# A change to a kernel

A Trainium2 kernel in Tile. Each change is traced through the code before it is run; then its result is given, and at the end why.

## The inputs

From the reference program:

~~~python
D_MODEL = 1024
BATCH = 1
SEQ = 1024
DEPTH = 2
DEC_BATCH = 8
DEC_SEQ = 16
PAST_LEN = 256
CHUNK = 64
Q_BLOCK = 128
D_POOL = D_MODEL // 2
POOL_WINDOWS = (2, 4, 8, 16)
N_POOL_GROUPS = 4
POOL_GROUP = D_POOL // N_POOL_GROUPS
POOL_HIST = max(POOL_WINDOWS) - 1
N_HEADS = 8
HEAD_DIM = 64
QK_DIM = 2 * HEAD_DIM
V_DIM = 2 * HEAD_DIM
Q_WIDTH = N_HEADS * QK_DIM
D_ATT = N_HEADS * V_DIM
ROPE_THETA = 10000.0
LN_EPS = 1e-5
RMS_EPS = 1e-5
ALPHA = (2 * DEPTH) ** 0.25
BETA = (8 * DEPTH) ** -0.25
IN_WIDTHS = (D_POOL, D_POOL, Q_WIDTH, Q_WIDTH, D_ATT, D_ATT, D_MODEL, D_MODEL)
IN_SPLITS = tuple(int(s) for s in np.cumsum(IN_WIDTHS)[:-1])
D_IN = sum(IN_WIDTHS)
kernel_name = "pool_diffattn_deepnorm_stream_step"
_drawn_inputs = setup_inputs
def setup_inputs(seed: int = 0) -> dict:
    key = jax.random.key(seed)
    ks = jax.random.split(key, 20)
    f32 = jnp.float32
    nrm = lambda k, shp: jax.random.normal(k, shp, f32)
    return {
        'x_prompt': nrm(ks[0], (BATCH, SEQ, D_MODEL)),
        'x_sample': nrm(ks[1], (DEC_BATCH, DEC_SEQ, D_MODEL)),
        'cache_k': nrm(ks[2], (DEPTH, DEC_BATCH, PAST_LEN, N_HEADS, QK_DIM)),
        'cache_v': nrm(ks[3], (DEPTH, DEC_BATCH, PAST_LEN, N_HEADS, V_DIM)),
        'state_pool': nrm(ks[4], (DEPTH, DEC_BATCH, POOL_HIST, D_POOL)),
        'ln_in_g': 1.0 + 0.02 * nrm(ks[5], (D_MODEL,)),
        'ln_in_b': 0.02 * nrm(ks[6], (D_MODEL,)),
        'w_in': nrm(ks[7], (DEPTH, D_MODEL, D_IN)) * D_MODEL ** -0.5,
        'w_pool': nrm(ks[8], (DEPTH, N_POOL_GROUPS, POOL_GROUP, POOL_GROUP)) * POOL_GROUP ** -0.5,
        'pool_scale': 1.0 + 0.02 * nrm(ks[9], (DEPTH, D_POOL)),
        'lambda_qk': 0.1 * nrm(ks[10], (DEPTH, 4, HEAD_DIM)),
        'subln_w': 1.0 + 0.02 * nrm(ks[11], (DEPTH, V_DIM)),
        'w_a': nrm(ks[12], (DEPTH, D_POOL, D_MODEL)) * (D_POOL ** -0.5) * BETA,
        'w_b': nrm(ks[13], (DEPTH, D_ATT, D_MODEL)) * (D_ATT ** -0.5) * BETA,
        'w_o': nrm(ks[14], (DEPTH, D_MODEL, D_MODEL)) * (D_MODEL ** -0.5) * BETA,
        'ln_g': 1.0 + 0.02 * nrm(ks[15], (DEPTH, D_MODEL)),
        'ln_b': 0.02 * nrm(ks[16], (DEPTH, D_MODEL)),
    }
def setup_inputs(seed=0):
    import zlib
    import numpy as np
    out = dict(_drawn_inputs(seed))
    spreads = {}
    factors = {'state_pool': 4.568,
     'ln_in_g': 2.679,
     'pool_scale': 23.392,
     'lambda_qk': 8.0,
     'subln_w': 54.395,
     'ln_in_b': 3.227}
    for name, (base, spread) in spreads.items():
        noise = np.random.default_rng([zlib.crc32(name.encode()), seed]).standard_normal(out[name].shape)
        drawn = base * np.exp(spread * noise) if base else spread * noise
        out[name] = __import__('jax').numpy.asarray(drawn.astype(out[name].dtype))
    for name, factor in factors.items():
        out[name] = (out[name] * factor).astype(out[name].dtype)
    return out
~~~

## The kernel

This version passes the check below. Parts that the changes do not touch are left out, as marked.

~~~python
import math
from contextlib import ExitStack
import numpy as np
import concourse.bass as bass
import concourse.tile as tile
from concourse import mybir
from concourse.masks import make_identity
from concourse._compat import with_exitstack
F32 = mybir.dt.float32
F32R = mybir.dt.float32r
AF = mybir.ActivationFunctionType
ALU = mybir.AluOpType
AX = mybir.AxisListType
P = 128
D = 1024
SEQ = 1024
DEPTH = 2
DB = 8
DS = 16
PAST = 256
T = SEQ + DB * DS
NT = T // P
NG = 3
GW = T // NG
H = 8
KD = D // P
HIST = 15
WINDOWS = (2, 4, 8, 16)
LN_EPS = 1e-5
RMS_EPS = 1e-5
ALPHA = (2 * DEPTH) ** 0.25
NEG = -1.0e30
# ... lines 33 to 38 stand in the diff
    nc = tc.nc
    V, S, G, PE = nc.vector, nc.scalar, nc.gpsimd, nc.tensor
    dma = nc.sync.dma_start
    const = ctx.enter_context(tc.tile_pool(name="const", bufs=1))
    small = ctx.enter_context(tc.tile_pool(name="small", bufs=3))
    xp = ctx.enter_context(tc.tile_pool(name="xp", bufs=1))
    wp = ctx.enter_context(tc.tile_pool(name="wp", bufs=1))
    dram = ctx.enter_context(tc.tile_pool(name="dram", bufs=1, space=bass.MemoryType.DRAM))
    psum = ctx.enter_context(tc.tile_pool(name="psum", bufs=1, space=bass.MemoryType.PSUM))
    def dr(name, shape):
        return dram.tile(shape, F32, tag=name, name=name)
    def bank(tag):
        return psum.tile([P, 512], F32, tag=tag, name="ps_" + tag, bufs=2 if tag == "tr" else 1)
    turn = [0]
    def ps_any():
        turn[0] += 1
        return bank(("lin", "tr", "o", "tr")[turn[0] % 4])
    def ps_two():
        return psum.tile([P, 2, 512], F32, tag="two", name="ps_two", bufs=2)
    pending = []
    def later(n, fn):
        pending.append([n, fn])
    def tick():
        due = []
        for e in pending:
            e[0] -= 1
            if e[0] <= 0:
                due.append(e)
        for e in due:
            pending.remove(e)
            e[1]()
    def flush():
        while pending:
            pending.pop(0)[1]()
    ident = const.tile([P, P], F32, name="ident")
# ... lines 74 to 81 left out
    G.memset(azt, 0.0)
    plan = []
    for l in range(DEPTH):
        for i in range(16):
            plan.append((a["wt"][l, U_Q + 2 * (i // 4) + (i % 2) + (U_K - U_Q if i % 4 >= 2 else 0)], KD, P))
        for u in range(2):
            for i in range(4):
                plan.append((a["wv"][l, u, i], 2, 512))
        for g in range(4):
            plan.append((a["wt"][l, U_PX + g], KD, P))
            plan.append((a["wt"][l, U_PG + g], KD, P))
        for d in range(KD):
            plan.append((a["wt"][l, U_GA + d], KD, P))
# ... lines 95 to 100 stand in the diff
        for u in range(2):
            for i in range(4):
                plan.append((a["wo"][l, u, i], 2, 512))
    class Weights:
        def __init__(self):
            self.staged = {}
            self.ready = {}
            self.nload = 0
            self.nsplit = 0
# ... lines 110 to 115 stand in the diff
                st = wp.tile([P, 1024], F32, tag="ws", name="ws", bufs=NS)
                dma(st[:, :k * n], src)
# ... lines 118 to 131 stand in the diff
                self.ready[i] = (hi[:, :c].rearrange("p (k n) -> p k n", k=k),
                                 lo[:, :c].rearrange("p (k n) -> p k n", k=k))
                self.nsplit += 1
                later(1, lambda: self.load(len(plan)))
        def get(self):
            i = self.nget
            self.nget += 1
# ... lines 139 to 144 stand in the diff
        wh, wl = w
        for k in range(nk):
            yield lambda k=k: (
                PE.matmul(ps, wh[:, k, :], xh[:, k, :], start=(k == 0), stop=False),
                PE.matmul(ps, wh[:, k, :], xl[:, k, :], start=False, stop=False),
                PE.matmul(ps, wl[:, k, :], xh[:, k, :], start=False, stop=(k == nk - 1)))
    def tmm(*args, **kw):
        for f in tmm_steps(*args, **kw):
            f()
    def nmm(ps, pieces, lh, ll, kp=2):
        n = len(pieces)
        for i, (wh, wl) in enumerate(pieces):
            for j in range(kp):
                k = kp * i + j
                PE.matmul(ps, lh(k), wh[:, j, :], start=(k == 0), stop=False)
                PE.matmul(ps, lh(k), wl[:, j, :], start=False, stop=False)
                PE.matmul(ps, ll(k), wh[:, j, :], start=False, stop=(k == n * kp - 1))
    def x_slot(g, which):
        return xp.tile([P, KD, GW], F32R, tag=f"x{g}{which}", name=f"x{g}{which}")
    def to_T(xn, t, xT):
        g, o = divmod(t, 3)
        if xT[0][g] is None:
            xT[0][g] = x_slot(g, "h")
            xT[1][g] = x_slot(g, "l")
        ps = ps_two()
        for b in range(2):
            for j in range(4):
                k = 4 * b + j
                PE.transpose(ps[:, b, j * P:(j + 1) * P], xn[:, k * P:(k + 1) * P], ident)
            hi = xT[0][g][:, 4 * b:4 * b + 4, o * P:(o + 1) * P]
            lo = xT[1][g][:, 4 * b:4 * b + 4, o * P:(o + 1) * P]
            src = ps[:, b, :].rearrange("p (j t) -> p j t", j=4)
            S.copy(hi, src)
            V.tensor_tensor(out=lo, in0=src, in1=hi.bitcast(F32), op=ALU.subtract)
    def ln_scale(stats):
        mv = small.tile([P, 2], F32, tag="mv", name="mv")
        V.bn_aggr(out=mv, in_=stats)
        ve = small.tile([P, 1], F32, tag="ve", name="ve")
        V.tensor_scalar(out=ve, in0=mv[:, 1:2], scalar1=LN_EPS, scalar2=None, op0=ALU.add)
# ... lines 184 to 200 stand in the diff
        return t
    x_d = [dr("x_d0", [T, D]), dr("x_d1", [T, D])]
    ctx.enter_context(tc.manual_schedule())
    def open_a1a(l):
        c = ctx.enter_context(ExitStack())
        return c, c.enter_context(tc.tile_pool(name=f"a1a_{l}", bufs=1, reuse_waits="tile"))
# ... lines 207 to 227 stand in the diff
    dma(cmask, a["cmask"])
# ... lines 229 to 259 stand in the diff
        ap_ctx, ap = opened or open_a1a(l)
        opened = None
        cos = ap.tile([P, T], F32, name="cos")
        sin = ap.tile([P, T], F32, name="sin")
        def rope_chunk(hp, kind, w1, w2, g):
            sc = (0.125, 1.0)[kind]
            c0 = g * GW
            ps = ps_two()
            p1, p2 = ps[:, 0, :GW], ps[:, 1, :GW]
            tmm(p1, w1, xh[g], xl[g])
            tmm(p2, w2, xh[g], xl[g])
            cg, sg = cos[:, c0:c0 + GW], sin[:, c0:c0 + GW]
            tt = [ap.tile([P, GW], F32, tag=f"rt{j}", name=f"rt{j}", bufs=2) for j in range(4)]
            def evac():
                for j, (pp, cc) in enumerate(((p1, cg), (p1, sg), (p2, cg), (p2, sg))):
                    V.scalar_tensor_tensor(out=tt[j], in0=pp, scalar=sc, in1=cc, op0=ALU.mult, op1=ALU.mult)
                G.tensor_tensor(out=tt[0], in0=tt[0], in1=tt[3], op=ALU.subtract)
                G.tensor_tensor(out=tt[2], in0=tt[2], in1=tt[1], op=ALU.add)
                dst = q_d if kind == 0 else kT
# ... lines 279 to 281 left out
                later(1, store)
            return evac
        def rope_pair():
            return W.get()[1], W.get()[1]
        if l == 0:
            W.fill()
        pq, pk = rope_pair(), rope_pair()
        first = True
        for g, what in ((0, "qk"), (1, "qk"), (2, "qk")):
            if l == 0:
                entry_upto(3 * g + 2)
            if first:
                dma(cos, a["cos"])
                dma(sin, a["sin"])
                first = False
            for kind, pr in ((0, pq), (1, pk)):
                ev = rope_chunk(0, kind, *pr, g)
                if g == 2:
# ... lines 300 to 308 stand in the diff
                for g in range(NG):
                    ev = rope_chunk(hp, kind, *pr, g)
                    if g == 2:
                        W.free(2)
                    ev()
                    tick()
        for u in range(2):
            pieces = [W.get()[1] for _ in range(4)]
            for t in range(NT):
                g, o = divmod(t, 3)
                ps = ps_any()
                nmm(ps, pieces, lambda k: xh[g][:, k, o * P:(o + 1) * P],
                    lambda k: xl[g][:, k, o * P:(o + 1) * P])
                if t == NT - 1:
                    W.free(4)
                vs = ap.tile([P, 512], F32, tag="vs", name="vs", bufs=2)
                S.copy(vs, ps)
                later(1, lambda t=t, u=u, vs=vs: dma(v_o[t * P:(t + 1) * P, u * 512:(u + 1) * 512], vs))
# ... lines 327 to 330 left out
        ap = ap_ctx.enter_context(tc.tile_pool(name=f"a1b_{l}", bufs=1, reuse_waits="tile"))
        lq = ap.tile([P, 4, 64], F32, tag="lq", name="lq")
        dma(lq.rearrange("p a b -> p (a b)"), a["lam"][l].to_broadcast([P, 256]))
        subc = small.tile([P, 1], F32, tag="subc", name="subc", bufs=2)
# ... lines 335 to 369 left out
        for pg in range(4):
# ... lines 371 to 392 left out
            while sh < win:
                nxt = ap.tile([P, XW], F32, tag=f"s{sh % 3}", name="sw")
                lo = 2 * sh - 1
# ... lines 396 to 400 left out
            w2 = W.get()[1]
            for g in range(NG):
                ps = ps_any()
                tmm(ps[:, :GW], w2, xh[g], xl[g])
                if g == 2:
                    W.free()
                sl = sg[:, g * GW:(g + 1) * GW]
                S.activation(out=sl, in_=ps[:, :GW], func=AF.Tanh, scale=0.5)
                V.scalar_tensor_tensor(out=sl, in0=sl, scalar=1.0, in1=ps[:, :GW], op0=ALU.add, op1=ALU.mult)
                tick()
            dma(a["o_hp"][l, pg * P:(pg + 1) * P, :], u[:, UW - HIST:UW])
            dma(a["o_hs"][l, pg * P:(pg + 1) * P], us[:, :, DS:])
            V.tensor_tensor(out=cur[:, HIST:HIST + win - 1], in0=cur[:, HIST:HIST + win - 1],
                            in1=cfix[:, pg, :win - 1], op=ALU.mult)
            V.scalar_tensor_tensor(out=pl[:, :SEQ], in0=cur[:, HIST:UW], scalar=1.0 / win, in1=u[:, HIST:UW],
                                   op0=ALU.mult, op1=ALU.subtract)
            V.scalar_tensor_tensor(out=pl[:, SEQ:].rearrange("p (b s) -> p b s", b=DB),
                                   in0=cur[:, UW:].rearrange("p (b s) -> p b s", b=DB)[:, :, HIST:],
# ... lines 419 to 424 stand in the diff
                ps = ps_any()
                tmm(ps[:, :GW], w1, xh[g], xl[g])
                if g == 2:
                    W.free()
                th = ap.tile([P, GW], F32, tag="th", name="th", bufs=4)
                S.activation(out=th, in_=ps[:, :GW], func=AF.Tanh, scale=0.5)
                ths.append(th)
                tick()
                if d == 0 and g == 1:
                    pool_mm(*todo_pool)
            w2 = W.get()[1]
            for g in range(NG):
                c = slice(g * GW, (g + 1) * GW)
                ps = ps_any()
                tmm(ps[:, :GW], w2, yah[:, :, c], yal[:, :, c], nk=4)
                if g == 2:
                    W.free()
                V.scalar_tensor_tensor(out=ths[g], in0=ths[g], scalar=1.0, in1=ps[:, :GW], op0=ALU.add, op1=ALU.mult)
                later(2, lambda d=d, c=c, m=ths[g]: dma(mt_d[d, :, 1, c], m))
                tick()
        flush()
        ap_ctx.close()
        ap_ctx = ctx.enter_context(ExitStack())
# ... lines 448 to 453 stand in the diff
                steps = list(tmm_steps(ps[:, :GW], w, xh[g], xl[g]))
                for i, f in enumerate(steps):
                    f()
                    if i in (2, 5):
                        yield
                if free:
                    W.free()
                th = ap.tile([P, GW], F32, tag="th", name="th", bufs=3)
                S.activation(out=th, in_=ps[:, :GW], func=AF.Tanh, scale=0.5)
# ... lines 463 to 472 stand in the diff
                for g in range(NG):
                    yield from unit_chunk(kind, d, w, g, g == NG - 1)
            ws = [(kind, d, W.get()[1]) for kind, d in order[-tail:]]
            for g in range(NG):
                for kind, d, w in ws:
                    yield from unit_chunk(kind, d, w, g, g == NG - 1)
                groups_done.append(g)
        groups_done = []
        heads = [dict() for _ in range(H + 1)]
        ITEMS = [0, 1, 2, 3, "d", 4, 5, 6, 7]
        def prep_load(h, m):
# ... lines 484 to 506 stand in the diff
            dma(vt, v_o[:SEQ, h * P:(h + 1) * P].rearrange("(b p) v -> p b v", p=P))
            heads[h]["vt"] = vt
        def load_dec(h):
            hd = heads[h]
            qn = ap.tile([P, P], F32, tag="qn", name="qn")
            kn = ap.tile([P, P], F32, tag="kn", name="kn")
            for hf in range(2):
                dma(qn[hf * 64:(hf + 1) * 64, :], q_d[hf, h * 64:(h + 1) * 64, SEQ:])
                dma(kn[hf * 64:(hf + 1) * 64, :], kT[hf, h * 64:(h + 1) * 64, SEQ:])
            vn = ap.tile([P, P], F32, tag="vn", name="vn")
            dma(vn, v_o[SEQ:, h * P:(h + 1) * P])
            hd["kc"] = []
            for g in range(2):
                kc = st4()
                dma(kc, a["ck"][l, h, :, 4 * g:4 * g + 4, :])
                hd["kc"].append(kc)
            hd["qkv"] = (qn, kn, vn)
# ... lines 524 to 530 left out
        def load_vc(h):
            heads[h]["vc"] = []
            for g in range(2):
                vc = st4()
                dma(vc, a["cv"][l, h, :, 4 * g:4 * g + 4, :])
                heads[h]["vc"].append(vc)
# ... lines 537 to 541 left out
        def s1_tile(h, i):
            hd = heads[h]
# ... lines 544 to 549 left out
            for m in range(2):
                qs, kh, kl = hd[m]
                s = ps_two()
                for b in range(nb):
                    PE.matmul(s[:, b, :cw], qs[:, i * P:(i + 1) * P], kh[:, b * c:b * c + cw], start=True, stop=False)
                    PE.matmul(s[:, b, :cw], qs[:, i * P:(i + 1) * P], kl[:, b * c:b * c + cw], start=False, stop=True)
                sps.append(s)
            for m in range(2):
                s = sps[m]
                V.memset(s[0:64, nb - 1, c - 64:c], NEG)
# ... lines 560 to 566 stand in the diff
                pt.append(p)
                lsum.append(ls_)
            hd["P", i] = (pt, lsum)
        def mix_tile(h, i):
            hd = heads[h]
            pt, lsum = hd["P", i]
            n = P * (i + 1)
            r2 = small.tile([P, 1], F32, tag="ar2", name="ar2")
            V.reciprocal(out=r2, in_=lsum[1])
            cc = small.tile([P, 1], F32, tag="acc", name="acc")
            V.scalar_tensor_tensor(out=cc, in0=lsum[0], scalar=nlam, in1=r2, op0=ALU.mult, op1=ALU.mult)
            V.scalar_tensor_tensor(out=pt[0][:, :n], in0=pt[1][:, :n], scalar=cc, in1=pt[0][:, :n],
                                   op0=ALU.mult, op1=ALU.add)
            V.reciprocal(out=hd["r1"][:, i:i + 1], in_=lsum[0])
        def s2a_tile(h, i):
            hd = heads[h]
            p = hd["P", i][0][0]
            ats = []
            for b0 in range(0, i + 1, 4):
                nn = min(4, i + 1 - b0)
                tr = bank("tr")
                for j in range(nn):
                    PE.transpose(tr[:, j * P:(j + 1) * P], p[:, (b0 + j) * P:(b0 + j + 1) * P], ident)
                at = ap.tile([P, 512], F32, tag="at", name="at", bufs=2)
# ... lines 591 to 594 left out
            V.tensor_copy(hd["osb"][:, i, :], o_ps)
            jk = ap.tile([P, P], F32, tag="jk", name="jk")
            S.activation(out=jk, in_=o_ps, func=AF.Square, accum_out=hd["ss"][:, i:i + 1])
        def s2b_tile(h, i):
            hd = heads[h]
            if i == 0:
                hd["osb"] = ap.tile([P, 9, P], F32, tag="osb", name="osb")
            o_ps = bank("o")[:, :P]
            for b in range(i + 1):
                PE.matmul(o_ps, hd["at"][b // 4][:, (b % 4) * P:(b % 4 + 1) * P], hd["vt"][:, b, :],
                          start=(b == 0), stop=(b == i))
            finish(hd, o_ps, i)
            del hd["P", i]
        def s1_dec(h):
            hd = heads[h]
            qn, kn, vn = hd["qkv"]
            qz = hd["qz"]
            sd = ps_two()
            for g in range(2):
                kc = hd["kc"][g]
                for j in range(4):
                    PE.matmul(sd[32 * j:32 * j + 32, g, :PAST],
                              qz[:, 4 * g + j].rearrange("p m s -> p (m s)"),
                              kc[:, j * PAST:(j + 1) * PAST], start=True, stop=True, tile_position=(0, 32 * j))
                PE.matmul(sd[:, g, PAST:PAST + P],
                          qz[:, 4 * g:4 * g + 4].rearrange("p b m s -> p (b m s)"), kn, start=True, stop=True)
            V.tensor_tensor(out=sd[:, :, PAST:PAST + P], in0=sd[:, :, PAST:PAST + P], in1=cmask, op=ALU.add)
# ... lines 622 to 628 stand in the diff
                             accum_out=dls[:, g:g + 1])
            hd["pd"] = (pdv, dls)
        def mix_dec(h):
            pdv, dls = heads[h]["pd"]
            rr = small.tile([P, 2], F32, tag="drc", name="drc")
            V.reciprocal(out=rr, in_=dls)
            V.tensor_scalar(out=rr, in0=rr, scalar1=sgn, scalar2=None, op0=ALU.mult)
            for g in range(2):
                V.tensor_scalar(out=pdv[:, g, :], in0=pdv[:, g, :], scalar1=rr[:, g:g + 1], scalar2=None,
                                op0=ALU.mult)
        def s2a_dec(h):
            pdv, _ = heads[h]["pd"]
            atl = ap.tile([P, DB * DS], F32, tag="atl", name="atl")
            heads[h]["atl"] = atl
            for g in range(2):
                tr = bank("tr")
                for j in range(3):
                    PE.transpose(tr[:, j * P:(j + 1) * P], pdv[:, g, j * P:(j + 1) * P], ident)
                tv = tr[:, :2 * P].rearrange("p (k u e m s) -> p k u e s m", k=2, u=2, e=2, m=2)
# ... lines 648 to 654 left out
        def s2b_dec(h):
# ... lines 656 to 658 left out
            for uu in range(4):
                PE.matmul(o_ps[32 * uu:32 * uu + 32, :], atl[:, 32 * uu:32 * uu + 32], vn, start=True, stop=False,
                          tile_position=(0, 32 * uu))
            for k in range(2):
                for e in range(2):
                    for uu in range(4):
                        g, u = divmod(uu, 2)
                        vcv = hd["vc"][g].rearrange("p (j k v) -> p j k v", j=4, k=2)
                        PE.matmul(o_ps[32 * uu:32 * uu + 32, :],
                                  azt[:, k, uu, e * 32:e * 32 + 32], vcv[:, 2 * u + e, k, :],
                                  start=False, stop=(k == 1 and e == 1), tile_position=(0, 32 * uu))
            finish(hd, o_ps, 8)
        def post_a(h):
            hd = heads[h]
            r1, ss, osb = hd["r1"], hd["ss"], hd["osb"]
            f = small.tile([P, 9], F32, tag="wv_", name="wv_", bufs=2)
            V.tensor_tensor(out=f, in0=r1, in1=r1, op=ALU.mult)
            V.tensor_tensor(out=f, in0=f, in1=ss, op=ALU.mult)
            V.tensor_scalar(out=f, in0=f, scalar1=1.0 / P, scalar2=RMS_EPS, op0=ALU.mult, op1=ALU.add)
# ... lines 678 to 706 stand in the diff
                if x is not None:
                    h, i = x
                    s2a_dec(h) if i == "d" else s2a_tile(h, i)
            def s2b(x):
                if x is None:
# ... lines 712 to 784 stand in the diff
        b_ctx = bc_ctx.enter_context(ExitStack())
# ... lines 786 to 810 stand in the diff
        c_ctx = bc_ctx.enter_context(ExitStack())
        ap = c_ctx.enter_context(tc.tile_pool(name=f"c_{l}", bufs=1, reuse_waits="tile"))
        last = l == DEPTH - 1
# ... lines 814 to 828 stand in the diff
            if n < len(cs):
                u, t = cs[n]
                out = []
                for kk in range(2):
                    h_ = ap.tile([P, 4, P], F32R, tag="mh", name="mh", bufs=3)
                    l_ = ap.tile([P, 4, P], F32R, tag="ml", name="ml", bufs=2)
                    src = mg[:, 4 * kk:4 * kk + 4, t * P:(t + 1) * P]
                    S.mul(h_, src, 0.5)
                    V.scalar_tensor_tensor(out=l_, in0=src, scalar=0.5, in1=h_.bitcast(F32),
                                           op0=ALU.mult, op1=ALU.subtract)
# ... lines 839 to 850 stand in the diff
                pieces = [W.get()[1] for _ in range(4)]
            ps = ps_any()
            mm = ms.pop(n)
            nmm(ps, pieces, lambda k: mm[k // 4][0][:, k % 4, :], lambda k: mm[k // 4][1][:, k % 4, :])
# ... lines 855 to 878 stand in the diff
    def cols(c0, n):
        return w_in[..., c0:c0 + n]
    def tiles(w):
        n = w.shape[-1] // P
        return w.reshape(DEPTH, KD, P, n, P).transpose(0, 3, 2, 1, 4)
    def rope_tiles(w):
        w = w.reshape(DEPTH, KD, P, 4, 2, 2, 2, 32)
        return w.transpose(0, 3, 6, 2, 1, 4, 5, 7).reshape(DEPTH, 8, P, KD, P)
# ... lines 887 to 893 left out
    r["x_prompt"] = f(inp["x_prompt"]).reshape(SEQ, D)
    r["x_sample"] = f(inp["x_sample"]).reshape(DB * DS, D)
# ... lines 896 to 904 left out
    st = np.asarray(inp["state_pool"]).reshape(DEPTH, DB, HIST, 4, P)
# ... lines 906 to 972 left out
~~~

## The check

Each version is built for the chip and then run in the instruction-level simulator with its race detector on. The run must end, and the outputs must be finite and agree with the reference within bounds. A version can fail by a data race, a semaphore race, a deadlock, NaN or inf, wrong values, a read of memory that it has not written, or a refusal by the build. The simulator fills memory that was never written with NaN and refuses most reads of bytes that still belong to an earlier tile. Tile gives a tile its slot at its first write; tiles of one tag take their slots in the order in which the code first writes them, while other ready work may be reordered; a deadlock over slots is found when the kernel is built.

## Change 1, to the kernel above

~~~diff
--- before.py
+++ after.py
@@ -33,6 +33,7 @@
 U_PX, U_PG, U_Q, U_K, U_GA, U_GB, U_AG = 0, 4, 8, 16, 24, 32, 40
 NU = 48
 NB = 6
+NW = 4
 NS = 2
 @with_exitstack
 def trunk(ctx, tc, a):
@@ -95,6 +96,7 @@
             plan.append((a["wa"][l, d], 4, P))
         for d in range(KD):
             plan.append((a["wt"][l, U_AG + d], KD, P))
+        for d in range(KD):
             plan.append((a["wt"][l, U_GB + d], KD, P))
         for d in range(KD):
             plan.append((a["wb"][l, d], KD, P))
@@ -110,6 +112,8 @@
             self.nfree = 0
             self.nget = 0
             self.lo_engine = V
+            self.live = []
+            self.limit = NB
         def load(self, upto):
             while self.nload < min(upto, len(plan), self.nsplit + NS):
                 src, k, n = plan[self.nload]
@@ -118,14 +122,20 @@
                 self.staged[self.nload] = st
                 self.nload += 1
         def fill(self):
-            while self.nsplit < min(len(plan), self.nfree + NB):
+            while self.nsplit < min(len(plan), self.nfree + self.limit):
                 i = self.nsplit
                 self.load(i + 1)
                 _, k, n = plan[i]
                 c = k * n
                 st = self.staged.pop(i)
-                hi = wp.tile([P, 1024], F32R, tag="wh", name="wh", bufs=NB)
-                lo = wp.tile([P, 1024], F32R, tag="wl", name="wl", bufs=NB)
+                if self.live.count(0) < NW:
+                    self.live.append(0)
+                    hi = wp.tile([P, 1024], F32R, tag="wh", name="wh", bufs=NW)
+                    lo = wp.tile([P, 1024], F32R, tag="wl", name="wl", bufs=NW)
+                else:
+                    self.live.append(1)
+                    hi = wp.tile([P, 1024], F32R, tag="fx", name="fx", bufs=2 * (NB - NW))
+                    lo = wp.tile([P, 1024], F32R, tag="fx", name="fx", bufs=2 * (NB - NW))
                 S.copy(hi[:, :c], st[:, :c])
                 self.lo_engine.tensor_tensor(out=lo[:, :c], in0=st[:, :c], in1=hi[:, :c].bitcast(F32),
                                              op=ALU.subtract)
@@ -139,6 +149,7 @@
             return i, self.ready.pop(i)
         def free(self, n=1):
             self.nfree += n
+            del self.live[:n]
             self.fill()
     W = Weights()
     def tmm_steps(ps, w, xh, xl, nk=KD):
@@ -184,17 +195,18 @@
         rs = small.tile([P, 1], F32, tag="rs", name="rs")
         G.tensor_tensor(out=rs, in0=ve, in1=mhalf[:, 0:1], op=ALU.pow)
         return mv, rs
-    def ln_norm(halves, mv, rs, gt, bt, pool, mul_eng):
+    def ln_norm(halves, mv, rs, pool, bufs):
         nm = small.tile([P, 1], F32, tag="nm", name="nm")
         V.scalar_tensor_tensor(out=nm, in0=mv[:, 0:1], scalar=-1.0, in1=rs, op0=ALU.mult, op1=ALU.mult)
-        xn = pool.tile([P, D], F32, tag="xn", name="xn", bufs=2)
+        xn = pool.tile([P, D], F32, tag="xn", name="xn", bufs=bufs)
         for b in range(2):
             S.activation(out=xn[:, b * 512:(b + 1) * 512], in_=halves[b], func=AF.Identity, bias=nm, scale=rs)
+        return xn
+    def ln_affine(xn, gt, bt, eng):
         for b in range(2):
             c = slice(b * 512, (b + 1) * 512)
-            mul_eng.tensor_tensor(out=xn[:, c], in0=xn[:, c], in1=gt[:, c], op=ALU.mult)
+            eng[b].tensor_tensor(out=xn[:, c], in0=xn[:, c], in1=gt[:, c], op=ALU.mult)
             G.tensor_tensor(out=xn[:, c], in0=xn[:, c], in1=bt[:, c], op=ALU.add)
-        return xn
     def bcast(pool, src, tag):
         t = pool.tile([P, D], F32, tag=tag, name=tag)
         dma(t, src.to_broadcast([P, D]))
@@ -207,21 +219,14 @@
     opened = open_a1a(0)
     xT = ([None] * NG, [None] * NG)
     entry = ctx.enter_context(ExitStack())
-    ep = entry.enter_context(tc.tile_pool(name="entry", bufs=1, reuse_waits="tile"))
-    e_x = {}
+    ep = entry.enter_context(tc.tile_pool(name="entry", bufs=1, side="right", reuse_waits="tile"))
+    e_x, e_mv, e_xn = {}, {}, {}
     def e_load(t):
-        x = ep.tile([P, D], F32, tag="x", name="x", bufs=3)
-        dma(x, a["x_prompt"][t * P:(t + 1) * P, :] if t < SEQ // P else a["x_sample"])
-        e_x[t] = x
-    def e_stats(t):
-        x = e_x[t]
-        st = small.tile([P, 2, 6], F32, tag="st", name="st")
-        for b in range(2):
-            V.bn_stats(out=st[:, b, :], in_=x[:, b * 512:(b + 1) * 512])
-        return ln_scale(st)
-    e_load(0)
-    e_load(1)
-    e_load(2)
+        if t < NT:
+            e_x[t] = ep.tile([P, D], F32, tag="x", name="x", bufs=3)
+            dma(e_x[t], a["x_prompt"][t * P:(t + 1) * P, :] if t < SEQ // P else a["x_sample"])
+    for t in range(3):
+        e_load(t)
     gt = bcast(ep, a["ln_in_g"], "gt")
     bt = bcast(ep, a["ln_in_b"], "bt")
     W.load(NS)
@@ -229,31 +234,42 @@
     dma(bdm, a["bdm"])
     dma(sab, a["sab"])
     dma(cfix, a["cfix"])
-    e_mv, e_xn = {}, {}
+    def e_stats(t):
+        x = e_x[t]
+        st = small.tile([P, 2, 6], F32, tag="st", name="st")
+        for b in range(2):
+            V.bn_stats(out=st[:, b, :], in_=x[:, b * 512:(b + 1) * 512])
+        e_mv[t] = ln_scale(st)
+    def e_norm(t):
+        x = e_x[t]
+        e_xn[t] = ln_norm([x[:, :512], x[:, 512:]], *e_mv.pop(t), ep, 3)
+        e_load(t + 3)
+    def e_affine(t):
+        ln_affine(e_xn[t], gt, bt, (V, V))
     def entry_steps():
-        for t in range(NT + 2):
-            if t < NT:
-                e_mv[t] = e_stats(t)
-            if 1 <= t <= NT:
-                u = t - 1
-                x = e_x[u]
-                e_xn[u] = ln_norm([x[:, :512], x[:, 512:]], *e_mv.pop(u), gt, bt, ep, V)
-                dma(x_d[0][u * P:(u + 1) * P, :], e_xn[u])
-                if u + 3 < NT:
-                    e_load(u + 3)
-            if t >= 2:
-                to_T(e_xn.pop(t - 2), t - 2, xT)
-            yield t - 2
+        for n in range(NT + 3):
+            if n < NT:
+                e_stats(n)
+            if 0 <= n - 1 < NT:
+                e_norm(n - 1)
+            if 0 <= n - 2 < NT:
+                e_affine(n - 2)
+            if n >= 3:
+                dma(x_d[0][(n - 3) * P:(n - 2) * P, :], e_xn[n - 3])
+                to_T(e_xn[n - 3], n - 3, xT)
+                yield n - 3
     estep = entry_steps()
     def entry_upto(t):
         for r in estep:
             if r >= t:
                 break
+    tail = None
     for l in range(DEPTH):
         lam_init = 0.8 - 0.6 * math.exp(-0.3 * l)
         q_d = dr(f"q_d{l}", [2, 512, T])
         mt_d = dr(f"mt_d{l}", [KD, P, 2, T])
-        yg_d = dr(f"yg_d{l}", [H, P, 2, T])
+        g_d = dr(f"g_d{l}", [H, P, T])
+        y_d = dr(f"y_d{l}", [H, P, T])
         kT = a["o_k"][l]
         v_o = a["o_v"][l]
         xh, xl = xT
@@ -300,9 +316,11 @@
                     W.free(2)
                 ev()
                 tick()
+        flush()
         if l == 0:
-            flush()
             entry.close()
+        else:
+            tail.close()
         for hp in range(1, H // 2):
             for kind in range(2):
                 pr = rope_pair()
@@ -419,6 +437,8 @@
                                    scalar=1.0 / win, in1=us[:, :, HIST:], op0=ALU.mult, op1=ALU.subtract)
             todo_pool = (pg, pl, wpl, sg)
         for d in range(KD):
+            if d == 4:
+                W.limit = NW
             w1 = W.get()[1]
             ths = []
             for g in range(NG):
@@ -448,6 +468,8 @@
         ap = ap_ctx.enter_context(tc.tile_pool(name=f"a2_{l}", bufs=1, reuse_waits="tile"))
         def st4():
             return ap.tile([P, 1024], F32, tag="st4", name="st4", bufs=2)
+        def fx():
+            return wp.tile([P, 1024], F32, tag="fx", name="fx", bufs=2 * (NB - NW))
         def filler():
             def unit_chunk(kind, d, w, g, free):
                 ps = bank("lin")
@@ -463,10 +485,10 @@
                 c = slice(g * GW, (g + 1) * GW)
                 if kind == 0:
                     V.scalar_tensor_tensor(out=th, in0=th, scalar=1.0, in1=ps[:, :GW], op0=ALU.add, op1=ALU.mult)
-                dst = yg_d[d, :, 1, c] if kind == 0 else mt_d[d, :, 0, c]
+                dst = g_d[d, :, c] if kind == 0 else mt_d[d, :, 0, c]
                 later(2, lambda: dma(dst, th))
                 yield
-            order = [(k, d) for d in range(H) for k in range(2)]
+            order = [(k, d) for k in range(2) for d in range(H)]
             tail = 3
             for kind, d in order[:-tail]:
                 w = W.get()[1]
@@ -484,23 +506,23 @@
             r0 = h * 64 + m * 32
             out = []
             for kind in range(2):
-                stg = st4()
+                stg = fx()
                 src = q_d if kind == 0 else kT
                 for dup in range(2):
                     for hf in range(2):
                         o = dup * 64 + hf * 32
                         dma(stg[o:o + 32, :], src[hf, r0:r0 + 32, :SEQ])
                 out.append(stg)
-            heads[h]["stg"] = out
+            heads[h]["stg", m] = out
         def prep_split(h, m):
-            sq, sk = heads[h].pop("stg")
+            sq, sk = heads[h].pop(("stg", m))
             qs = ap.tile([P, SEQ], F32R, tag=f"qs{m}", name="qs")
             S.copy(qs, sq)
             V.tensor_tensor(out=qs[64:, :], in0=sq[64:, :], in1=qs[64:, :].bitcast(F32), op=ALU.subtract)
             kh = ap.tile([P, SEQ], F32R, tag=f"kh{m}", name="kh")
             S.copy(kh, sk)
             kl = ap.tile([P, SEQ], F32R, tag=f"kl{m}", name="kl")
-            V.tensor_tensor(out=kl, in0=sk, in1=kh.bitcast(F32), op=ALU.subtract)
+            G.tensor_tensor(out=kl, in0=sk, in1=kh.bitcast(F32), op=ALU.subtract)
             heads[h][m] = (qs, kh, kl)
         def load_v(h):
             vt = ap.tile([P, 8, P], F32, tag="vt", name="vt", bufs=2)
@@ -560,7 +582,7 @@
                 sv = s[:, 0:nb, 0:c]
                 nm = small.tile([P, 1], F32, tag="anm", name="anm", bufs=4)
                 V.tensor_reduce(out=nm, in_=sv, axis=AX.XY, op=ALU.max, negate=True)
-                p = ap.tile([P, 1024], F32, tag="p", name="p", bufs=4)
+                p = ap.tile([P, 1024], F32, tag="p", name="p", bufs=3)
                 ls_ = small.tile([P, 1], F32, tag="als", name="als", bufs=4)
                 S.activation(out=p[:, :n].rearrange("p (b c) -> p b c", b=nb), in_=sv, func=AF.Exp,
                              bias=nm, accum_out=ls_)
@@ -622,7 +644,7 @@
             dnm = small.tile([P, 2], F32, tag="dnm", name="dnm")
             V.tensor_reduce(out=dnm, in_=sd[:, :, :PAST + P], axis=AX.X, op=ALU.max, negate=True)
             dls = small.tile([P, 2], F32, tag="dls", name="dls")
-            pd = ap.tile([P, 1024], F32, tag="p", name="p", bufs=4)
+            pd = ap.tile([P, 1024], F32, tag="p", name="p", bufs=3)
             pdv = pd[:, :768].rearrange("p (g c) -> p g c", g=2)
             for g in range(2):
                 S.activation(out=pdv[:, g, :], in_=sd[:, g, :PAST + P], func=AF.Exp, bias=dnm[:, g:g + 1],
@@ -678,29 +700,46 @@
             G.tensor_tensor(out=f, in0=f, in1=mhalf[:, :9], op=ALU.pow)
             G.tensor_tensor(out=f, in0=f, in1=r1, op=ALU.mult)
             G.tensor_tensor(out=osb, in0=osb, in1=f.unsqueeze(2).to_broadcast([P, 9, P]), op=ALU.mult)
-        def post_b(h):
+        def post_b(h, direct=False):
             osb = heads[h]["osb"]
-            for b0 in range(0, 9, 3):
+            gsb = heads[h]["gsb"]
+            for g in range(NG):
+                c = slice(g * GW, (g + 1) * GW)
                 tr = bank("tr")
                 for j in range(3):
-                    PE.transpose(tr[:, j * P:(j + 1) * P], osb[:, b0 + j, :], ident)
+                    PE.transpose(tr[:, j * P:(j + 1) * P], osb[:, 3 * g + j, :], ident)
                 ysb = ap.tile([P, GW], F32, tag="th", name="ysb", bufs=3)
-                S.activation(out=ysb, in_=tr[:, :GW], func=AF.Copy, scale=subc)
-                later(1, lambda b0=b0, ysb=ysb: dma(yg_d[h, :, 0, b0 * P:(b0 + 3) * P], ysb))
+                V.scalar_tensor_tensor(out=ysb, in0=tr[:, :GW], scalar=subc, in1=gsb[:, c], op0=ALU.mult,
+                                       op1=ALU.mult)
+                if direct:
+                    y_hilo(h, g, ysb)
+                else:
+                    dma(y_d[h, :, c], ysb)
         yh, yl = [None] * NG, [None] * NG
-        def y_load(h, g):
-            t = st4()
-            c = slice(g * GW, (g + 1) * GW)
-            tv = t[:, :2 * GW].rearrange("p (a t) -> p a t", a=2)
-            dma(tv, yg_d[h, :, :, c])
-            return tv
-        def y_split(h, g, tv):
+        yst = {}
+        def g_load(h):
+            t = ap.tile([P, T], F32, tag="gsb", name="gsb")
+            dma(t, g_d[h])
+            heads[h]["gsb"] = t
+        def y_load(h, n, g):
+            t = fx()
+            tv = t[:, :n * GW].rearrange("p (a t) -> p a t", a=n)
+            dma(tv, y_d[h:h + n, :, g * GW:(g + 1) * GW].rearrange("h p t -> p h t"))
+            yst[h, g] = (tv, n)
+        def y_hilo(h, g, src, n=1):
             if yh[g] is None:
                 yh[g] = x_slot(g, "h")
                 yl[g] = x_slot(g, "l")
-            G.tensor_tensor(out=tv[:, 0], in0=tv[:, 0], in1=tv[:, 1], op=ALU.mult)
-            S.copy(yh[g][:, h, :], tv[:, 0])
-            V.tensor_tensor(out=yl[g][:, h, :], in0=tv[:, 0], in1=yh[g][:, h, :].bitcast(F32), op=ALU.subtract)
+            hi, lo = yh[g][:, h:h + n, :], yl[g][:, h:h + n, :]
+            if n == 1:
+                hi, lo = yh[g][:, h, :], yl[g][:, h, :]
+            S.copy(hi, src)
+            V.tensor_tensor(out=lo, in0=src, in1=hi.bitcast(F32), op=ALU.subtract)
+        def y_split(h, g):
+            tv, n = yst.pop((h, g))
+            y_hilo(h, g, tv, n) if n > 1 else y_hilo(h, g, tv[:, 0])
+        SUBS = {0: 1, 1: 1, 2: 1, 3: 2, "d": 2, 4: 2, 5: 2, 6: 3, 7: 4}
+        posted = []
         def attention():
             prev = None
             def s2a(x):
@@ -712,73 +751,104 @@
                     return
                 h, i = x
                 s2b_dec(h) if i == "d" else s2b_tile(h, i)
-                if i == "d" and h + 1 < H:
-                    prep_load(h + 1, 0)
-            prep_load(0, 0)
+            def prep(h):
+                for m in range(2):
+                    prep_load(h, m)
+            prep(0)
             load_v(0)
+            yield
             yield
             prep_split(0, 0)
             yield
-            prep_load(0, 1)
+            prep_split(0, 1)
             yield
             yield
-            prep_split(0, 1)
-            yield
+            load_dec(0)
             for h in range(H):
                 start_head(h)
                 for n, i in enumerate(ITEMS):
+                    s2a(prev)
                     if i == "d":
                         mk_qz(h)
                         s1_dec(h)
-                        load_vc(h)
                     else:
                         s1_tile(h, i)
-                    if n == 0:
-                        load_dec(h)
-                    if n == 6 and h + 1 < H:
-                        load_v(h + 1)
-                    if n == 8 and h + 1 < H:
+                    if i == 7 and h + 1 < H:
                         prep_split(h + 1, 0)
                     yield
                     if n == 1 and h > 0:
                         post_b(h - 1)
-                    if n == 8 and h + 1 < H:
-                        prep_load(h + 1, 1)
-                    s2a(prev)
-                    yield
+                        posted.append(h - 1)
                     s2b(prev)
                     mix_dec(h) if i == "d" else mix_tile(h, i)
                     prev = (h, i)
-                yield
-                s2a(prev)
-                yield
-                s2b(prev)
-                prev = None
-                post_a(h)
-                if h + 1 < H:
-                    prep_split(h + 1, 1)
-                yield
+                    if n == 0 and h > 0:
+                        post_a(h - 1)
+                        g_load(h - 1)
+                    if i == 1 and h + 1 < H:
+                        prep_load(h + 1, 0)
+                        prep_load(h + 1, 1)
+                    if i == 2:
+                        load_vc(h)
+                    if i == 4 and h + 1 < H:
+                        load_v(h + 1)
+                        load_dec(h + 1)
+                    if i == 7 and h + 1 < H:
+                        prep_split(h + 1, 1)
+                    for _ in range(SUBS[i] - 1):
+                        yield
+            s2a(prev)
             yield
-            post_b(H - 1)
+            s2b(prev)
+            post_a(H - 1)
+            g_load(H - 1)
+        ytodo = [(hn, g) for g in range(NG) for hn in ((0, 2), (2, 2), (4, 2), (6, 1))]
+        ylive = []
+        def y_step():
+            if ylive and ylive[0][2] <= 0:
+                h, g, _ = ylive.pop(0)
+                y_split(h, g)
+            for e in ylive:
+                e[2] -= 1
+            if ytodo and len(ylive) < 3:
+                (h, n), g = ytodo[0]
+                if g in groups_done and h + n - 1 in posted and len(posted) >= H - 1:
+                    ytodo.pop(0)
+                    y_load(h, n, g)
+                    ylive.append([h, g, 2])
         fil = filler()
         att = attention()
         W.lo_engine = G
+        W.limit = NW
         for _ in att:
-            if next(fil, 0) == 0:
-                pass
+            next(fil, None)
             tick()
+            y_step()
         for _ in fil:
             tick()
+            y_step()
+        W.lo_engine = V
+        W.limit = NB
+        while ytodo or ylive:
+            tick()
+            y_step()
+        w0 = W.get()[1]
+        bps = [ps_two(), ps_two()]
+        part = []
+        for g in range(NG):
+            ps = bps[g // 2][:, g % 2, :GW]
+            st = list(tmm_steps(ps, w0, yh[g], yl[g]))
+            for f in st[:KD - 1]:
+                f()
+            part.append((ps, st[KD - 1]))
+            if g == 1:
+                post_b(H - 1, direct=True)
         flush()
-        W.lo_engine = V
-        ys = [(h, g) for g in range(NG) for h in range(H)]
-        tvs = {}
-        for n in range(len(ys) + 2):
-            if n < len(ys):
-                tvs[n] = y_load(*ys[n])
-            if n >= 2:
-                y_split(*ys[n - 2], tvs.pop(n - 2))
         ap_ctx.close()
+        tail = ctx.enter_context(ExitStack())
+        cp = tail.enter_context(tc.tile_pool(name=f"cp_{l}", bufs=1, side="right", reuse_waits="tile"))
+        zb = cp.tile([P, 3, 512], F32, name="zb")
+        stats = cp.tile([P, NT, 2, 6], F32, name="stats")
         bc_ctx = ctx.enter_context(ExitStack())
         bp = bc_ctx.enter_context(tc.tile_pool(name=f"bc_{l}", bufs=1, reuse_waits="tile"))
         mg = bp.tile([P, KD, T], F32, name="mg")
@@ -786,25 +856,29 @@
         ap = b_ctx.enter_context(tc.tile_pool(name=f"b_{l}", bufs=1, reuse_waits="tile"))
         chunks = [(d, g) for d in range(KD) for g in range(NG)]
         gates = {}
-        def g_load(n):
+        def g_load_(n):
             if n < len(chunks):
                 d, g = chunks[n]
-                t = ap.tile([P, 2, GW], F32, tag="mt", name="mt", bufs=4)
+                t = ap.tile([P, 2, GW], F32, tag="mt", name="mt", bufs=3)
                 dma(t, mt_d[d, :, :, g * GW:(g + 1) * GW])
                 gates[n] = t
         for n in range(3):
-            g_load(n)
+            g_load_(n)
         for n, (d, g) in enumerate(chunks):
-            if g == 0:
-                w = W.get()[1]
-            ps = ps_any()
-            tmm(ps[:, :GW], w, yh[g], yl[g])
+            if d == 0:
+                ps, f = part[g]
+                f()
+            else:
+                if g == 0:
+                    w = W.get()[1]
+                ps = ps_any()[:, :GW]
+                tmm(ps, w, yh[g], yl[g])
             if g == 2:
                 W.free()
             t = gates.pop(n)
-            V.scalar_tensor_tensor(out=t[:, 0], in0=t[:, 0], scalar=1.0, in1=ps[:, :GW], op0=ALU.add, op1=ALU.mult)
+            V.scalar_tensor_tensor(out=t[:, 0], in0=t[:, 0], scalar=1.0, in1=ps, op0=ALU.add, op1=ALU.mult)
             G.tensor_tensor(out=mg[:, d, g * GW:(g + 1) * GW], in0=t[:, 0], in1=t[:, 1], op=ALU.add)
-            g_load(n + 3)
+            later(1, lambda n=n: g_load_(n + 3))
             tick()
         flush()
         b_ctx.close()
@@ -814,15 +888,13 @@
         xT = ([None] * NG, [None] * NG)
         dst = a["o_y"] if last else x_d[1]
         za = xp.tile([P, 6, 512], F32, tag="x2h", name="za")
-        zb = ap.tile([P, 3, 512], F32, name="zb")
-        stats = ap.tile([P, NT, 2, 6], F32, name="stats")
         cs = [(u, t) for u in range(2) for t in range(NT)]
         zs, ms, mvs, xns = {}, {}, {}, {}
         def z_load(n):
             if n < len(cs):
                 u, t = cs[n]
                 z = (za[:, t, :] if t < 6 else zb[:, t - 6, :]) if u == 0 else \
-                    ap.tile([P, 512], F32, tag="z1", name="z1", bufs=2)
+                    cp.tile([P, 512], F32, tag="z1", name="z1", bufs=2)
                 dma(z, x_d[l][t * P:(t + 1) * P, u * 512:(u + 1) * 512])
                 zs[u, t] = z
         def m_split(n):
@@ -839,12 +911,16 @@
                     out.append((h_, l_))
                 ms[n] = out
         def norm_step(t):
-            xns[t] = ln_norm([zs.pop((0, t)), zs.pop((1, t))], *mvs.pop(t), gt, bt, ap, G)
+            xns[t] = ln_norm([zs.pop((0, t)), zs.pop((1, t))], *mvs.pop(t), cp, 2)
+        def affine_step(t):
+            ln_affine(xns[t], gt, bt, (V, G))
             later(1, lambda: dma(dst[t * P:(t + 1) * P, :], xns[t]))
+        def t_step(t):
+            if not last:
+                to_T(xns[t], t, xT)
         z_load(0)
-        z_load(1)
-        gt = bcast(ap, a["ln_g"][l], "gt")
-        bt = bcast(ap, a["ln_b"][l], "bt")
+        gt = bcast(cp, a["ln_g"][l], "gt")
+        bt = bcast(cp, a["ln_b"][l], "bt")
         m_split(0)
         for n, (u, t) in enumerate(cs):
             if t == 0:
@@ -855,24 +931,31 @@
             if t == NT - 1:
                 W.free(4)
             m_split(n + 1)
+            if u == 1 and t >= 1:
+                norm_step(t - 1)
             z = zs[u, t]
             V.scalar_tensor_tensor(out=z, in0=z, scalar=ALPHA, in1=ps, op0=ALU.mult, op1=ALU.add)
             V.bn_stats(out=stats[:, t, u, :], in_=z)
-            z_load(n + 2)
+            z_load(n + 1)
             if u == 1:
                 mvs[t] = ln_scale(stats[:, t])
                 if t >= 1:
-                    norm_step(t - 1)
-                if t >= 2 and not last:
-                    to_T(xns[t - 2], t - 2, xT)
+                    affine_step(t - 1)
+                if t >= 2:
+                    t_step(t - 2)
             tick()
         norm_step(NT - 1)
-        if not last:
-            to_T(xns[NT - 2], NT - 2, xT)
-            to_T(xns[NT - 1], NT - 1, xT)
-        flush()
-        c_ctx.close()
-        bc_ctx.close()
+        affine_step(NT - 1)
+        t_step(NT - 2)
+        if last:
+            flush()
+            c_ctx.close()
+            bc_ctx.close()
+            tail.close()
+        else:
+            c_ctx.close()
+            bc_ctx.close()
+            later(1, lambda t_step=t_step: t_step(NT - 1))
 def _layout(inp):
     f = np.ascontiguousarray
     w_in = np.asarray(inp["w_in"]).reshape(DEPTH, KD, P, 7168)
~~~

### Trace

1. Hunks in order.
- `NW = 4`. The plan splits `U_AG` and `U_GB` into two loops.
- `Weights` gains `live` and `limit`, and pairs go to `wh`/`wl` (4 slots each) or `fx` (4 slots).
- `ln_norm` is split into norm and affine. The entry becomes a four-deep pipeline on the right side, with `x` 3 and `xn` 3.
- `yg_d` becomes `g_d` and `y_d`. `flush()` runs in each layer, and `tail.close()` at l=1. `W.limit = NW` is set at d==4.
- Filler order is changed. `prep_load` uses `fx`, `kl` moves to G, and `p` goes from 4 to 3 slots.
- `post_b` multiplies by `gsb`. `y_load`/`y_split` handle head pairs. The attention order is rewritten.
- The first wb unit is pre-accumulated in `two` banks. `cp` is on the right, `mt` has 3 slots, and the norm of phase C is reordered, with its last transpose deferred into layer 1.

2. Does the weight order match? The filler's `[(k, d) for k in range(2) for d in range(H)]` takes AG 0..7 and then GB 0..7. The plan now has the AG loop, then the GB loop, then wb. The destinations are `g_d[d]` for kind 0 and `mt_d[d,:,0]` for kind 1, as phase B expects. These agree.

3. Can a weight pair still sit in `fx` when attention loads into it? At d==4 `live` holds 6 entries, at most two of them 1. Units d=4,5,6 free six, so all old entries go. New ones come only when fewer than 4 are live, so `live.count(0) < NW` holds and they are zeros. At attention `fx` is free. `limit = NB` returns after the filler, but `fill` runs only in `free`, first at d=0,g=2 of phase B, after every `y_split`. Frees are FIFO within each tag. Phase C's four `get`s fit in 6.

4. `fx` inside attention: `prep(0)` writes 4 tiles, and both splits read them before head 0. `prep_load(h+1, 0/1)` at i==1 writes 4, after the previous head's splits at i==7. `y_load` starts only when `len(posted) >= H - 1`, in head 7, where no prep follows; at most 3 are live. This holds.

5. Attention segments: 5 prelude yields, then SUBS sums to 18 per head. The filler uses 3 segments per chunk, 9 per unit, 144 in all. `g_load(0)` comes in segment 25, and `g_d[0]` was complete by about segment 10. `g_load(h-1)` is near 18h+7, while the unit ends at 9h. The read always follows the write in code order.

6. `th` has 3 slots and `post_b` writes three `ysb` in a row. Is a filler store pending then? Chunk tiles are written in segments 3c and stored at tick 3c+1. `post_b` runs in segment 26+18(h-1), which is 2 mod 3. No store is pending, so the three fit.

7. `p` with 3 slots: the order is now `s2a(prev)`, then `s1_tile`. The transposes of the previous `p[0]` come first, and its `p[1]` was read by the mix. Nothing is live when two are written; the decode item writes one. That closes.

8. `st4` keeps `bufs=2`. `load_dec(h)` fills both with kc before head h reaches its decode item, and `load_vc(h)` now comes at i==2, while `s1_dec(h)` reads kc only at "d". Four tiles want two slots, so the vc DMA waits for later matmuls. Is there a cycle? In head 0, vc is issued in segment 9 and `s1_dec` in segment 11. What stands behind vc on the sync queue in between is the `th` store of tick 10 and perhaps weight loads. The `th` written in segment 9 needs only a store of tick 4. Split weights come from stages loaded a unit earlier. `qn`, `kn` and kc were loaded before vc. PE can therefore reach the kc matmuls without any DMA behind vc. Does the builder accept a slot wait on code further on? The passing version had one: `z_load(n + 2)` wrote the third `z1` of two before `norm_step` read the first. It is slow but acyclic.

9. Other attention tiles. `load_dec(h+1)` follows `s2b(prev)`=dec at i==4, so `vn` is free, and `qn`/`kn` were read at "d". For `vt`, `load_v(h+1)` comes after `s2b` of (h-1,7). `osb` of head h is first written at n==1 after `post_b(h-1)`. `gsb` is reloaded one head after its reader. `qs`/`kh`/`kl` are rewritten after `s1_tile(h,7)`.
`r1` of head h is written by the mix of item 0, before `post_a(h-1)` reads the old one; its tile line is left out. It needs two slots. `small` has bufs=3 by default, but the line is unseen.

10. Operands. G writes `kl` from SBUF only, so the PSUM ban of the Trainium skill's "PSUM — Partial Sum Buffer" is kept. `post_b` on V has one PSUM input, `tr`, the other being `gsb`. For n=2, `tv` is [P,2,384], matching `yh[g][:, h:h+2, :]`.

11. Does `y_hilo` overwrite x while it is in use? The `x{g}` slot is taken after `groups_done` has g, that is after the tail's last read. Order (0,2),(2,2),(4,2),(6,1) covers heads 0..6. Head 7 comes from `post_b(direct=True)`, and only `st[KD - 1]` reads row 7, in phase B.

12. Split accumulation: g=0 and g=1 use the two banks of `bps[0]`, and g=2 uses a bank of `bps[1]`. `post_b` uses `tr`, and later units use `ps_any`. The skill's rule that a start clears bits over its own bank and quadrants leaves these groups intact. `W.free()` at g==2 comes after all three last steps.

13. Entry: n=3 is the first yield. `xn` live are n-1, n-2, n-3, three slots. `x` is reloaded after the norm reads it. At n=11 the last tile, 8, is transposed.

14. Phase C: `norm_step(t-1)` writes `xn`, with `xn(t-2)` live until `t_step(t-2)`; two slots. `z_load(n+1)` keeps at most two `z1`. x2h is re-taken at `t_step(6)`, after `norm_step(7)`; `za` is done.
The deferred `t_step(8)` reads `xT`, `last` and `xns` late. None is rebound before phase C of layer 1. The first tick, after g=0 kind 0, fires it, and `xh[2]` is read at g=2. The store's `dst` is still `x_d[1]`. `tail.close()` follows `flush()`.

15. Space in a2. wp 57344, xp 73728. a2: 8192+24576+8192+1536+12288+4096+4608+512+512+4608+4608 = 73728, plus `qz` about 1024. Sum 205824, against 205312 before (p lost 4096, `gsb` adds 4608). Phase C with cp is 57344+73728+27056+36864+10240 = 205232. Of about 208 KiB about 7,000 remain for const and small, partly unseen; growth is 512.

16. Weighing: no printed line gives a fault. The riskiest new access is the vc load over live kc, closed by `PE.matmul(... kc[:, j * PAST:(j + 1) * PAST] ...)` needing no DMA behind it. What remains is the unseen `r1` tile and the last few KiB. The forecast is that it passes; failing that, a deadlock over slots.

Verdict before the run: it passes the check (chance of passing: 77 in 100).

### Result

The version passed the check.

## Why change 1 passed

A near version deadlocked:

~~~text
DeadlockException: Deadlock detected!
Tile ps_lin_4590 (needed by I-4591, InstMatmult from kernel.py::159) is waiting for a slot of tag 'lin' of pool 'psum' (bufs=1); all of that tag's slots are held by ps_lin_4548.
Tile fx_4526 (needed by I-4527, InstDMACopy from kernel.py::512) is waiting for a slot of tag 'fx' (without tag= or offset=, a tile's tag is its name) of pool 'wp' (bufs=4); all of that tag's slots are held by fx_4187, fx_4188, fx_4237, fx_4238.
If the tiles on a line above must be live at the same time, raise bufs= for their tag or give some of them another tag.
  line 1039, in kernel: with tile.TileContext(nc) as tc:
~~~

From that version to this one:

~~~diff
--- before.py
+++ after.py
@@ -438,4 +438,6 @@
             todo_pool = (pg, pl, wpl, sg)
         for d in range(KD):
+            if d == 4:
+                W.limit = NW
             w1 = W.get()[1]
             ths = []
~~~

The change makes weights and attention staging share tag `fx`, with `bufs=2 * (NB - NW)`, that is 4 slots. `fill` puts a pair there when `self.live.count(0) < NW` fails, and `prep(0)` writes four `fx` tiles before any filler unit has freed a weight.

`if d == 4: W.limit = NW` empties the tag in time. Six pairs are then live. The units d=4, 5 and 6 free two each, so all six go. A later pair is made only with fewer than four live, so it takes `wh`/`wl`. At `prep(0)` no weight holds `fx`.

The near version lacks only those two lines. Its limit stays `NB` until just before the attention loop, which stops new pairs but leaves those already placed. The message shows the effect: `fx_4526`, needed by a DMA, waits while `fx_4187`, `fx_4188`, `fx_4237` and `fx_4238` fill the tag. These are two weight pairs: their numbers run in twos, as `fill` makes `hi` and then `lo`, and they precede the tiles of `prep(0)`.

They are released only as filler units run, and the matmul I-4591 waits for `lin`, held by `ps_lin_4548`. Likely the activation that reads this bank stands on the scalar engine behind `S.copy(qs, sq)` of `prep_split(0, 0)`, which is written before it and waits for the blocked load; `th` itself still has free slots at this first chunk. That middle link is not in the message. The deciding rule, slots of one tag against their holders, comes from the message and the code.

On a chip. No chip run of this version is shown, and a pass in the simulator leaves that open.

The trace in hindsight. The forecast was right. Step 3 decided it: it counts "Units d=4,5,6 free six, so all old entries go", and adds that new ones come only when fewer than 4 are live, which is exactly what the near version lacks. One clause of step 8 is false, without effect on the verdict: the `th` written in segment 9 is the third tile of three slots and needs no store; the one of segment 12 is the first to need the store of tick 4. Step 16 names the `vc` load over live `kc` as the riskiest access; the near run shows the `fx` hand-over as a place that does fail, though step 3 had closed it.

Step 9 left `r1` open on left-out lines, and step 15 left the last 7,000 bytes or so partly unseen; the pass settles both for the build and simulator. It also settles the acyclic order argued loosely in step 8, where the weight loads behind `vc` were only "perhaps".

To carry over. When a change lets prefetched weights and a later phase's staging tiles share one tag, count which weights still hold its slots at the first staging write. Check that the prefetch limit drops early enough for every such weight to be freed before that write.
